# A change to a kernel

A Trainium2 kernel in raw Bass. Each change is traced through the code before it is run; then its result is given, and at the end why.

## The inputs

From the reference program:

~~~python
D_MODEL = 1024
BATCH = 1
SEQ = 1024
DEPTH = 1
GRID_W = 64
CTX_LEN = 256
MIX_WIDTH = D_MODEL
POOL_WIDTH = MIX_WIDTH // 2
S5_WIDTH = MIX_WIDTH - POOL_WIDTH
POOL_WINDOWS = (2, 4, 8, 16)
N_POOL_GROUPS = len(POOL_WINDOWS)
POOL_CH = POOL_WIDTH // N_POOL_GROUPS
S5_GROUP = 16
S5_GROUPS = S5_WIDTH // S5_GROUP
S5_STATE = 64
D_FF = 2816
N_MOD = 9
EPS = 1e-6
DT_MIN = 1e-3
DT_MAX = 1e-1
kernel_name = "hybrid_pool_s5_macaron_dit_layer"
_drawn_inputs = setup_inputs
def setup_inputs(seed: int = 0) -> dict:
    key = jax.random.key(seed)
    ks = jax.random.split(key, 24)
    f32 = jnp.float32
    D, F, G, P = D_MODEL, D_FF, S5_GROUPS, S5_STATE
    nrm = lambda k, shape, s: jax.random.normal(k, shape, f32) * s
    n_idx = jnp.arange(P, dtype=f32)
    log_dt = jax.random.uniform(ks[14], (DEPTH, 2, G), f32, math.log(DT_MIN), math.log(DT_MAX))
    return {
        "x": nrm(ks[0], (BATCH, SEQ, D), 1.0),
        "c": nrm(ks[1], (BATCH, D), 1.0),
        "ctx": nrm(ks[2], (BATCH, CTX_LEN, D), 1.0),
        "c_ctx": nrm(ks[3], (D,), 1.0),
        "norm_g": 1.0 + nrm(ks[4], (DEPTH, 3, D), 0.02),
        "w_ada": nrm(ks[5], (DEPTH, D, N_MOD * D), 0.5 * D ** -0.5),
        "b_ada": nrm(ks[6], (DEPTH, N_MOD * D), 0.01),
        "ffn_w1": nrm(ks[7], (DEPTH, 2, D, F), D ** -0.5),
        "ffn_w3": nrm(ks[8], (DEPTH, 2, D, F), D ** -0.5),
        "ffn_w2": nrm(ks[9], (DEPTH, 2, F, D), F ** -0.5),
        "w_in": nrm(ks[10], (DEPTH, D, MIX_WIDTH), D ** -0.5),
        "pool_w": nrm(ks[11], (DEPTH, N_POOL_GROUPS, POOL_CH, POOL_CH), POOL_CH ** -0.5),
        "pool_scale": 1.0 + nrm(ks[12], (DEPTH, POOL_WIDTH), 0.02),
        "s5_a_re": -0.5 + nrm(ks[13], (DEPTH, 2, G, P), 0.01),
        "s5_a_im": math.pi * n_idx + nrm(ks[15], (DEPTH, 2, G, P), 0.01),
        "s5_log_dt": log_dt,
        "s5_b_re": nrm(ks[16], (DEPTH, G, P, S5_GROUP), (2.0 * S5_GROUP) ** -0.5),
        "s5_b_im": nrm(ks[17], (DEPTH, G, P, S5_GROUP), (2.0 * S5_GROUP) ** -0.5),
        "s5_c_re": nrm(ks[18], (DEPTH, 2, G, S5_GROUP, P), (2.0 * P) ** -0.5),
        "s5_c_im": nrm(ks[19], (DEPTH, 2, G, S5_GROUP, P), (2.0 * P) ** -0.5),
        "s5_d": nrm(ks[20], (DEPTH, S5_WIDTH), 1.0),
        "s5_w_glu": nrm(ks[21], (DEPTH, S5_WIDTH, S5_WIDTH), S5_WIDTH ** -0.5),
        "w_out": nrm(ks[22], (DEPTH, MIX_WIDTH, D), MIX_WIDTH ** -0.5),
        "final_g": 1.0 + nrm(ks[23], (D,), 0.02),
    }
def setup_inputs(seed=0):
    import zlib
    import numpy as np
    out = dict(_drawn_inputs(seed))
    spreads = {}
    factors = {'ctx': 64.0,
     'c_ctx': 64.0,
     'norm_g': 8.0,
     'b_ada': 5.814,
     'pool_scale': 70.92,
     's5_a_re': 64.0,
     's5_a_im': 51.872,
     's5_log_dt': 63.64,
     's5_b_re': 64.0,
     's5_b_im': 64.0,
     's5_c_re': 64.0,
     's5_c_im': 64.0,
     'final_g': 25.312,
     's5_d': 3.399,
     's5_w_glu': 4.553}
    for name, (base, spread) in spreads.items():
        noise = np.random.default_rng([zlib.crc32(name.encode()), seed]).standard_normal(out[name].shape)
        drawn = base * np.exp(spread * noise) if base else spread * noise
        out[name] = __import__('jax').numpy.asarray(drawn.astype(out[name].dtype))
    for name, factor in factors.items():
        out[name] = (out[name] * factor).astype(out[name].dtype)
    return out
~~~

## The kernel

This version passes the check below. Parts that the changes do not touch are left out, as marked.

~~~python
from contextlib import ExitStack
import numpy as np
import concourse.bass as bass
from concourse import mybir
P = 128
F32 = mybir.dt.float32
F32R = mybir.dt.float32r
I32 = mybir.dt.int32
ALU = mybir.AluOpType
ACT = mybir.ActivationFunctionType
KB = 1024
D = 1024
DK = D // P
# ... lines 14 to 17 left out
FR = NF // NR
TB = 512
HALF = 512
GW = 64
GR = SEQ // GW
WINDOWS = (2, 4, 8, 16)
G, ST, GC = 32, 64, 16
T = 8
SCAN_STEPS = 8
NS = 4
V_POOL = 5
KL, KC = SEQ // T, CTX // T
EPS = 1e-6
SL = KL // NS
FIX = 16
S5_LOADS = 13
MAGIC = 12582912.0
# ... lines 35 to 39 left out
def hybrid_layer(nc, x, c, ctx_tok, c_ctx, norm_g, w_ada, b_ada, ffn_w1, ffn_w3, ffn_w2, w_in,
# ... lines 41 to 43 left out
    def at(name, shape, kb, dt=F32):
        return nc.alloc_sbuf_tensor_at(name, shape, dt, offset=base + int(kb * KB))
    xl = at("xl", [P, T, D], 0)
    gate = at("gate", [P, 2, D], 32)
    ident = at("ident", [P, P], 40)
# ... lines 49 to 51 left out
    gcol = at("gcol", [P, 5, DK], 41.53125)
    bcol = at("bcol", [P, 5, DK], 41.6875)
    ssq = at("ssq", [P, 4], 41.84375)
    rs = at("rs", [P, 6, 4], 41.875)
    gb = at("gb", [P, 3, DK], 207.75)
    xc = at("xc", [P, 2, D], 42)
    h_hi = at("h_hi", [P, DK, TB], 50, F32R)
    h_lo = at("h_lo", [P, DK, TB], 66, F32R)
# ... lines 60 to 67 left out
    xn = at("xn", [P, 4, D], 174)
    h32 = at("h32", [P, 2, TB], 190)
    sg = at("sg", [P, 2, TB], 194)
    a32 = at("a32", [P, 2, TB], 198)
    evt = at("evt", [P, 2, HALF], 202)
# ... lines 73 to 79 stand in the diff
    bn = at("bn", [P, 2, G, GC], 102)
    cn = at("cn", [P, 2, G, GC], 106)
    bb = at("bb", [P, 2, G, GC], 110)
    craw = at("craw", [P, 2, 4, P], 114)
    bf = at("bf", [P, 2, G, GC], 102)
# ... lines 85 to 101 stand in the diff
    dt2 = at("dt2", [G, 8, 2], 204.5)
    dt2i = at("dt2i", [G, 2], 204.75, I32)
    pt = at("pt", [P, 2, 4, G], 205)
# ... lines 105 to 109 left out
    S = at("S", [P, KL, 2, 2, 16], 126)
    Sc = at("Sc", [P, KC, 2, 2, 16], 42)
    scn = at("scn", [P, 2, 2, NS, 2, 16], 118)
# ... lines 113 to 120 stand in the diff
    Hk = at("Hk", [P, 2, G, KL], 174)
    bxa = at("bxa", [P, 23 * GW], 102)
    bxb = at("bxb", [P, 23 * GW], 108)
    y = at("y", [P, T, G * GC], 126)
# ... lines 125 to 131 left out
    w_dram = nc.dram_tensor("w_dram", [2, P, G, P], F32, kind="Internal").ap()
    k_dram = nc.dram_tensor("k_dram", [GC, G, 15 * GC], F32, kind="Internal").ap()
    a_dram = nc.dram_tensor("a_dram", [2, P, SL, G], F32, kind="Internal").ap()
    u_dram = nc.dram_tensor("u_dram", [4, P, CTX + SEQ], F32, kind="Internal").ap()
    xl_d = x.rearrange("o (k t) c -> k (o t) c", t=T)
# ... lines 137 to 143 left out
    BLOCKS = [dict(ffn=0, ctx=True, t0=0, gate=0), dict(ffn=0, ctx=False, t0=0, gate=1),
# ... lines 145 to 166 left out
    MIX = [dict(ctx=False, t0=0), dict(ctx=False, t0=4)]
# ... lines 168 to 179 left out
    ev = 0
# ... lines 181 to 190 left out
    PREPS = [dict(ctx=True, t0=0, col=0, ev=0), dict(ctx=False, t0=0, col=2, ev=0),
# ... lines 192 to 202 left out
        p["q0"] = tiles0
        tiles0 += p["nt"]
    Q_FINAL = tiles0
    AD = {0: [], 1: list(range(0, 10)), 2: list(range(10, 20)), 3: list(range(20, 24)), 4: []}
    AD_COLS, AD_GATE_MIX, AD_COLS2, AD_ALL = 8, 12, 20, 24
# ... lines 208 to 217 left out
    def mix_tile(tb, j, lo):
        if tb == 0:
            return (h_lo if lo else h_hi)[:, j, :]
# ... lines 221 to 226 stand in the diff
        def sem(name):
            return ctx.enter_context(nc.semaphore(name))
        ps = ctx.enter_context(nc.psum_tensor("ps", [P, 8, 512], F32))
        vec_ld, xc_ld, xl_ld, s5_ld, fg_ld = (sem(n) for n in ("vec_ld", "xc_ld", "xl_ld", "s5_ld", "fg_ld"))
        ada_ld = [sem(f"ada_ld{i}") for i in range(2)]
        ad_ld = [sem(f"ad_ld{i}") for i in range(2)]
        up_ld = [sem(f"up_ld{i}") for i in range(4)]
        dn_ld = [sem(f"dn_ld{i}") for i in range(4)]
        const_ok, vec_t, vec_ok, sil_ok = (sem(n) for n in ("const_ok", "vec_t", "vec_ok", "sil_ok"))
        dve_step, pool_step = sem("dve_step"), sem("pool_step")
        ang_ok, sin_ok, q4_ok, q4_t, q4_ev, ct_t, ct_ev = (
            sem(n) for n in ("ang_ok", "sin_ok", "q4_ok", "q4_t", "q4_ev", "ct_t", "ct_ev"))
        gb_ok, mod_t, mod_ev = sem("gb_ok"), sem("mod_t"), sem("mod_ev")
        ad_acc, ad_t, ad_ev = sem("ad_acc"), sem("ad_t"), sem("ad_ev")
        pw_ok, vp_v_ok, vd_ok, w_ok, bf_ok, vt_t, vt_ev, kt_t, kt_ev = (
            sem(n) for n in ("pw_ok", "vp_v_ok", "vd_ok", "w_ok", "bf_ok", "vt_t", "vt_ev", "kt_t", "kt_ev"))
        v_st, w_st, k_st, a_st, setup_ok = sem("v_st"), sem("w_st"), sem("k_st"), sem("a_st"), sem("setup_ok")
        sq_ok, rstd_ok, xn_ok, ht_ok, hhi_ok, h32_ok, hlo_ok = (
            sem(n) for n in ("sq_ok", "rstd_ok", "xn_ok", "ht_ok", "hhi_ok", "h32_ok", "hlo_ok"))
        up_hi_ok, up_lo_ok, up_used = sem("up_hi_ok"), sem("up_lo_ok"), sem("up_used")
        dn_hi_ok, dn_lo_ok, dn_used = sem("dn_hi_ok"), sem("dn_lo_ok"), sem("dn_used")
        silu_ok, prod_ok, ahi_ok, alo_ok = sem("silu_ok"), sem("prod_ok"), sem("ahi_ok"), sem("alo_ok")
        gated, added = sem("gated"), sem("added")
        pj_ev = sem("pj_ev")
        u_st = [sem(f"u_st{i}") for i in range(3)]
        u_ld, uc_ld, vt_ld, m_ld, w_ld, glu_ld, pws_ld = (
# ... lines 253 to 261 left out
        def _(sp):
            ld = sp.dma_start
# ... lines 264 to 270 left out
            for d in range(2):
                ld(dt2[:, 0, d:d + 1], s5_log_dt[0, d].rearrange("(g o) -> g o", o=1)).then_inc(s5_ld, 16)
                for i, src in enumerate((s5_b_re, s5_b_im)):
                    ld(bn[d * ST:(d + 1) * ST, i, :, :], src[0].rearrange("g p c -> p g c")).then_inc(s5_ld, 16)
                for i, src in enumerate((s5_c_re, s5_c_im)):
                    ld(craw[:, i, :, d * ST:(d + 1) * ST],
                       src[0, d].rearrange("(i g) c p -> (g c) i p", g=8)).then_inc(s5_ld, 16)
            ld(dm[:, :, :].rearrange("p g c -> p (g c)"), s5_d[0:1, :].broadcast_to([GC, G * GC])).then_inc(s5_ld, 16)
            ld(xc[:, :, :], xc_d).then_inc(xc_ld, 16)
            for q in range(6):
                if q >= 2:
                    sp.wait_ge(mod_t, q - 1)
                ld(ada[:, q % 2, :, :], ada_d[:, :, q * 512:(q + 1) * 512]).then_inc(ada_ld[q % 2], 16)
            def load_up(n):
                if n >= 4:
                    sp.wait_ge(up_lo_ok, n - 3)
                ld(up_raw[:, n % 4, :, :], up_src[n]).then_inc(up_ld[n % 4], 16)
            def load_dn(n):
                if n >= 4:
                    sp.wait_ge(dn_lo_ok, n - 3)
                ld(dn_raw[:, n % 4, :], dn_src[n]).then_inc(dn_ld[n % 4], 16)
            def load_ffn(b, transposed):
                for r in range(NR):
                    for u in range(2 * FR):
                        load_up(b["up0"] + r * 2 * FR + u)
                        if r == 0 and u % 2 == 1 and u // 2 < len(b["ad"]):
                            n = b["ad"][u // 2]
                            if u == 1:
                                sp.wait_ge(ht_ok, transposed)
                                sp.wait_ge(hlo_ok, transposed)
# ... lines 301 to 312 stand in the diff
            for n in range(UP_MIX, UP_F2 - 4):
                load_up(n)
            uc = u_dram[:, :, 0:CTX].rearrange("c (g i) (s k) -> s i (c g) k", i=GC, s=T)
            ul = u_dram[:, :, CTX:].rearrange("c (g i) (s k) -> s i (c g) k", i=GC, s=T)
            def store_u(i, n0, n1):
                ld(u_dram[:, :, n0:n1].rearrange("c p n -> p c n"), hs[:, :, n0:n1]).then_inc(u_st[i], 16)
            sp.wait_ge(pj_ev, 8)
            store_u(0, CTX, CTX + TB)
            sp.wait_ge(pj_ev, 12)
            store_u(1, 0, CTX)
            sp.wait_ge(u_st[0], 16)
            sp.wait_ge(dn_used, DN_MIX)
            for s in range(4):
                ld(U[s * GC:(s + 1) * GC, :, :], ul[s]).then_inc(u_ld, 16)
            sp.wait_ge(u_st[1], 16)
            for s in range(T):
                ld(Uc[s * GC:(s + 1) * GC, :, :], uc[s]).then_inc(uc_ld, 16)
            for n in range(UP_F2 - 4, UP_F2):
                load_up(n)
            sp.wait_ge(hlo_ok, 8 * 6)
            sp.wait_ge(added, MIX[0]["ev0"])
            ld(vt[:, :, :, :], v_dram).then_inc(vt_ld, 16)
            sp.wait_ge(pj_ev, 20)
            store_u(2, CTX + TB, CTX + 2 * TB)
            sp.wait_ge(u_st[2], 16)
            for s in range(4, T):
                ld(U[s * GC:(s + 1) * GC, :, :], ul[s]).then_inc(u_ld, 16)
            ld(pws[:, :, :], pool_w[0].rearrange("k c d -> c k d")).then_inc(pws_ld, 16)
            sp.wait_ge(up_used, UP_F2)
            for s in range(T):
                ld(M[s * GC:(s + 1) * GC, :, :], k_dram[:, :, (7 - s) * GC:(15 - s) * GC]).then_inc(m_ld, 16)
            ld(wy[1][:, :, :], w_dram[1]).then_inc(w_ld, 16)
            sp.wait_ge(gated, MIX[0]["ev0"])
            ld(a8re[:, :, :], a_dram[0]).then_inc(a8_ld, 16)
# ... lines 347 to 354 stand in the diff
                for u in range(16):
                    load_dn(mx["dn0"] + u)
            sp.wait_ge(m32_ok, 16)
            load_ffn(BLOCKS[3], 56)
            sp.wait_ge(gated, BLOCKS[3]["ev0"])
            ld(gate[:, 0, :], final_g.rearrange("(o n) -> o n", o=1).broadcast_to([P, D])).then_inc(fg_ld, 16)
            load_ffn(BLOCKS[4], 0)
            for t in range(T):
                sp.wait_ge(fin_ok, t + 1)
                ld(out_d[:, t, :], xl[:, t, :]).then_inc(out_st, 16)
            sp.wait_ge(out_st, 16 * T)
        @block.gpsimd
        def _(pool):
            gp = nc.gpsimd
            count = [0]
            def step(ins):
                count[0] += 1
                ins.then_inc(pool_step, 1)
                pool.wait_ge(pool_step, count[0])
# ... lines 374 to 388 left out
            def cmul(outr, outi, ar, ai, br, bi, ta, tb, neg=False):
                step(gp.tensor_tensor(ta, ar, br, ALU.mult))
                step(gp.tensor_tensor(tb, ai, bi, ALU.mult))
                step(gp.tensor_tensor(outr, ta, tb, ALU.add if neg else ALU.subtract))
                step(gp.tensor_tensor(ta, ar, bi, ALU.mult))
                step(gp.tensor_tensor(tb, ai, br, ALU.mult))
                step(gp.tensor_tensor(outi, ta, tb, ALU.subtract if neg else ALU.add))
# ... lines 396 to 411 left out
            gp.tensor_copy(pt[:, 0, 0, 0:1], pw[:, 0, 0, 0:1]).then_inc(pw_ok, 1)
# ... lines 413 to 415 left out
            gp.tensor_copy(pt[:, 0, 1, 0:1], pw[:, 0, 0, 0:1]).then_inc(vp_v_ok, 1)
            pool.wait_ge(ct_ev, 2)
# ... lines 418 to 420 left out
            step(gp.memset(bk[0:ST], 0.0))
            a8 = pw[:, 8, :, :].rearrange("p a (h g) -> p a h g", h=2)
            for i in range(2):
# ... lines 424 to 439 stand in the diff
            for gh in range(2):
                gs_ = slice(gh * 16, gh * 16 + 16)
                pool.wait_ge(vt_ev, 8 * (gh + 1))
                for i in range(2):
                    pool.dma_start(v_dram[:, i, gs_, :], vts[:, :, i, :]).then_inc(v_st, 16)
                pool.wait_ge(kt_ev, 16 * (gh + 1))
                step(gp.tensor_tensor(kp[:, :, 7, :], kp[:, :, 7, :], dm[:, gs_, :], ALU.add))
                pool.dma_start(k_dram[:, gs_, :], kp[:, :, :, :].rearrange("p g n c -> p g (n c)")).then_inc(k_st, 16)
# ... lines 448 to 455 stand in the diff
                        e = st["ev0"] + hh * nt + t
                        pool.wait_ge(gated, e + 1)
                        dst = xt(st, t)[:, (hh % 2) * HALF:(hh % 2 + 1) * HALF]
                        gp.tensor_tensor(dst, dst, evt[:, e % 2, :], ALU.add).then_inc(added, 1)
            for b in BLOCKS[:3]:
# ... lines 461 to 509 left out
        def _(act):
            sa = nc.scalar.activation
            def modulation(q):
                m, h = q // 2, q % 2
                act.wait_ge(mod_t, q + 1)
                if m == 1:
                    act.wait_ge(gb_ok, 1)
                for cond in range(2):
                    if m == 2:
                        ins = sa(gate[:, 1 - cond, h * 512:(h + 1) * 512], ps[:, 4 + 2 * (q % 2) + cond, :], ACT.Copy, scale=0.5)
                    else:
                        for j in range(4):
                            k = 4 * h + j
                            src = ps[:, 4 + 2 * (q % 2), 2 * j + cond:2 * j + cond + 1]
                            ins = mod_column(src, m, 2 * (1 - cond), k)
                ins.then_inc(mod_ev, 1)
# ... lines 526 to 531 left out
            def ad_evict(n):
# ... lines 533 to 538 left out
                for cond in range(2 if m < 5 else 1):
                    src = ps[:, 4 + 2 * (n % 2) + cond, :]
# ... lines 541 to 545 left out
                ins.then_inc(ad_ev, 1)
            def v_evict(gh):
                for i in range(8):
                    act.wait_ge(vt_t, gh * 8 + i + 1)
                    if gh and i == 0:
                        act.wait_ge(v_st, 32)
                    sa(vts[:, 2 * i:2 * i + 2, :, :].rearrange("p g a n -> p (g a n)"), ps[:, i % 2, :], ACT.Copy).then_inc(vt_ev, 1)
            def k_evict(gh):
                for i in range(16):
                    act.wait_ge(kt_t, gh * 16 + i + 1)
# ... lines 556 to 561 stand in the diff
            sa(scol[:, :, :].rearrange("p a k -> p (a k)"), vcol[:, 0:16], ACT.Silu).then_inc(sil_ok, 1)
# ... lines 563 to 568 stand in the diff
            sa(sm[:, 4, :], sm[:, 3, :], ACT.Sin).then_inc(sin_ok, 1)
            sa(sm[:, 5, :], sm[:, 3, :], ACT.Sin, scale=0.5).then_inc(sin_ok, 1)
            modulation(2)
# ... lines 572 to 577 stand in the diff
            k_evict(0)
            v_evict(1)
            k_evict(1)
            def conv_up(n):
# ... lines 582 to 584 left out
                sa(up_hi[:, n % 2], up_raw[:, n % 4], ACT.Copy).then_inc(up_hi_ok, 1)
            def conv_dn(n):
                act.wait_ge(dn_ld[n % 4], 16 * (n // 4 + 1))
# ... lines 588 to 611 stand in the diff
                u, dd, F = b["up0"], b["dn0"], b["F0"]
                for r in range(NR):
                    for f in range(FR):
# ... lines 615 to 620 left out
                        sa(sg[:, (F + f) % 2, 0:nk], ps[:, 4 * r + 2 * (f % 2), 0:nk], ACT.Silu).then_inc(silu_ok, 1)
                        fn[nxt[1][0]](nxt[1][1])
                        act.wait_ge(prod_ok, F + f + 1)
                        sa(a_hi[:, f, 0:nk], a32[:, (F + f) % 2, 0:nk], ACT.Copy).then_inc(ahi_ok, 1)
# ... lines 625 to 644 left out
            def final_squares(g4):
                for t in range(4):
                    if g4 == 0:
                        act.wait_ge(added, BLOCKS[4]["ev0"])
                        act.wait_ge(ht_ok, 64)
                        act.wait_ge(rstd_ok, len(PREPS))
                    else:
# ... lines 652 to 661 stand in the diff
            ffn(BLOCKS[1], PREPS[2], BLOCKS[2]["up0"])
            ffn(BLOCKS[2], PREPS[3], PROJ[0]["up0"])
            for pi, pr in enumerate(PROJ):
                if pi:
                    hi_of_h(PREPS[3 + pi], 0, 8)
# ... lines 667 to 672 left out
            for i in range(4):
                act.wait_ge(sc_t, i + 1)
                cc, gh = i // 2, i % 2
                src = ps[:, i, :].rearrange("p (g k) -> p k g", k=KC)
                sa(Sc[0:ST, :, gh, cc, :], src[0:ST], ACT.Copy)
                sa(Sc[ST:P, ::-1, gh, cc, :], src[ST:P], ACT.Copy).then_inc(sc_ev, 1)
            for i in range(16):
                act.wait_ge(sl_t, i + 1)
                cc, g4 = i % 2, i // 2
                src = ps[:, 4 + i % 4, :].rearrange("p (g k) -> p k g", k=KL)
# ... lines 683 to 687 left out
            def enter(gh, k0, k1):
                hs_ = slice(16 * gh, 16 * gh + 16)
                for a in range(2):
                    src = S[:, k0:k1, gh, a, :].rearrange("p k g -> p g k")
# ... lines 692 to 741 left out
        def _(dve):
            ve = nc.vector
            tt, ts, stt = ve.tensor_tensor, ve.tensor_scalar, ve.scalar_tensor_tensor
            count = [0]
            def step(ins):
                count[0] += 1
                ins.then_inc(dve_step, 1)
                dve.wait_ge(dve_step, count[0])
            def exp(dst, src, k, f, ki):
# ... lines 751 to 756 left out
                step(ve.tensor_copy(ki, k))
                step(ts(ki, ki, 23, None, ALU.logical_shift_left))
                step(ts(k, f, 1.0 / 5040, None, ALU.mult))
                for n in (720, 120, 24, 6, 2, 1):
# ... lines 761 to 766 stand in the diff
                          in1=vcol[:, 16 + 8 * n:24 + 8 * n], op0=ALU.add, op1=ALU.mult)
            ins.then_inc(gb_ok, 1)
            dve.wait_ge(s5_ld, 16 * S5_LOADS)
            are, aim = sm[:, 0, :], sm[:, 1, :]
# ... lines 771 to 781 left out
            ts(th, th, 1.0, None, ALU.mult).then_inc(ang_ok, 1)
# ... lines 783 to 798 left out
            step(tt(ta, ta, tb, ALU.add))
            step(tt(cr, ta, den, ALU.mult))
            step(tt(ta, ai, are, ALU.mult))
# ... lines 802 to 807 stand in the diff
                step(tt(outr, ta, tb, ALU.add if neg else ALU.subtract))
                step(tt(ta, ar, bi, ALU.mult))
                step(tt(tb, ai, br, ALU.mult))
                step(tt(outi, ta, tb, ALU.subtract if neg else ALU.add))
# ... lines 812 to 814 left out
            dve.wait_ge(ct_ev, 2)
# ... lines 816 to 819 left out
            ve.tensor_copy(dt2[:, 4, :], dt2[:, 1, :]).then_inc(vd_ok, 1)
# ... lines 821 to 823 left out
            ve.tensor_copy(dt2[:, 5, :], dt2[:, 1, :]).then_inc(w_ok, 1)
            def ad_sum(n, part, parts=4):
# ... lines 826 to 828 left out
                if part == 0:
                    dve.wait_ge(ad_ld[n % 2], 16 * (n // 2 + 1))
                    if n >= 2:
                        dve.wait_ge(ad_t, n - 1)
                each = len(ops) // parts
                for i in range(part * each, (part + 1) * each):
# ... lines 835 to 838 left out
                    else:
                        dve.wait_ge(dve_step, count[0] - 1)
                        ins = stt(out=a, in0=adx[:, n % 2, k, :], scalar=sc, in1=a, op0=ALU.mult, op1=ALU.add)
                    ins.then_inc(dve_step, 1)
                    count[0] += 1
# ... lines 844 to 890 stand in the diff
            def lo_dn(n):
                dve.wait_ge(dn_hi_ok, n + 1)
                tt(dn_lo[:, n % 2], dn_raw[:, n % 4], dn_hi[:, n % 2].bitcast(F32), ALU.subtract).then_inc(dn_lo_ok, 1)
            def gated_tile(e, t, g_row, hh, bank):
                if e >= 2:
                    dve.wait_ge(added, e - 1)
                tt(evt[:, e % 2, :], ps[:, bank + t, :], gate[:, g_row, hh * HALF:(hh + 1) * HALF], ALU.mult).then_inc(gated, 1)
            def ffn(b, prep, look):
                nt = 2 if b["ctx"] else 4
                nk = nt * P
                u, dd, F = b["up0"], b["dn0"], b["F0"]
                fn = {"u": lo_up, "d": lo_dn}
                for r in range(NR):
                    for f in range(FR):
                        nxt = [("u", u + 2 * f + 2), ("u", u + 2 * f + 3)] if f < FR - 1 else [("d", dd), ("d", dd + 1)]
                        fn[nxt[0][0]](nxt[0][1])
                        n = F + f
# ... lines 908 to 913 stand in the diff
                            dve.wait_ge(ahi_ok, n - 1)
                            dve.wait_ge(alo_ok, n - 1)
                        tt(a32[:, n % 2, 0:nk], sg[:, n % 2, 0:nk], ps[:, 4 * r + 2 * (f % 2) + 1, 0:nk], ALU.mult).then_inc(prod_ok, 1)
                        if ad is not None:
# ... lines 918 to 922 left out
                        tt(a_lo[:, f, 0:nk], a32[:, n % 2, 0:nk], a_hi[:, f, 0:nk].bitcast(F32), ALU.subtract).then_inc(alo_ok, 1)
# ... lines 924 to 927 left out
                        if r == 1 and prep is None and f == 6:
                            final_scale(0)
                    for i in range(2 * FR):
                        if i in (FR - 1, 2 * FR - 1):
# ... lines 932 to 937 stand in the diff
                                gated_tile(e0 + t, t, b["gate"], hh, 4 * bank_set(r, hh))
                                if t == nt // 2 - 1:
                                    if i == FR - 1:
# ... lines 941 to 956 left out
            def final_scale(g4):
                rstd(len(PREPS) + g4, 4, Q_FINAL + 4 * (g4 + 1))
                dve.wait_ge(fg_ld, 16)
# ... lines 960 to 968 stand in the diff
            ffn(BLOCKS[1], PREPS[2], BLOCKS[2]["up0"])
            ffn(BLOCKS[2], PREPS[3], PROJ[0]["up0"])
            for pi, pr in enumerate(PROJ):
                if pi:
                    split_h(PREPS[3 + pi], 0, 8)
                for j, mt in enumerate(pr["tiles"]):
# ... lines 975 to 978 left out
                    src = ps[:, 4 + j % 4, :]
                    if pr["ctx"]:
                        ve.tensor_copy(hs[:, mt - 4, 0:CTX].rearrange("p (s i k) -> p s i k", s=4, i=2),
                                       src[:, 0:CTX].rearrange("p (i k s) -> p s i k", s=4, i=2)).then_inc(pj_ev, 1)
# ... lines 983 to 1079 left out
            for i in range(32):
                if i % 8 == 7:
                    mx, hh = MIX[i // 16], (i // 8) % 2
# ... lines 1083 to 1101 left out
        def _(pe):
            mm = nc.tensor.matmul
            tr = nc.tensor.transpose
# ... lines 1105 to 1113 left out
            def modulation(q):
                m = q // 2
                pe.wait_ge(ada_ld[q % 2], 16 * (q // 2 + 1))
                if q >= 2:
                    pe.wait_ge(mod_ev, q - 1)
                if m == 2:
                    for cond in range(2):
                        o = ps[:, 4 + 2 * (q % 2) + cond, :]
                        for k in range(DK):
                            mm(o, scol[:, cond, k:k + 1].broadcast_to([P, P]), ada[:, q % 2, k, :], start=k == 0, stop=False)
                        for j in range(4):
                            bc = 44 + 4 * q + j
                            ins = mm(o[:, j * P:(j + 1) * P], vcol[:, bc:bc + 1].broadcast_to([P, P]), ident[:, :], start=False, stop=j == 3)
                else:
                    for j in range(4):
                        for k in range(DK):
                            ins = mm(ps[:, 4 + 2 * (q % 2), 2 * j:2 * j + 2], ada[:, q % 2, k, j * P:(j + 1) * P], scol[:, :, k],
                                     start=k == 0, stop=k == DK - 1)
                ins.then_inc(mod_t, 1)
            def ad_columns(n):
                m = 3 + n // 4
                pe.wait_ge(ad_acc, n + 1)
                if n >= 2:
                    pe.wait_ge(ad_ev, n - 1)
                for cond in range(2 if m < 5 else 1):
                    o = ps[:, 4 + 2 * (n % 2) + cond, :]
                    sums = [acc[:, n % 2, cond, :]] if m < 5 else [acc[:, n % 2, i, :] for i in range(2)]
                    if m % 3 == 2:
                        for i, a in enumerate(sums):
                            mm(o[:, 0:256], ones[:, :], a, start=i == 0, stop=False)
                        for j in range(2):
                            bc = 44 + 24 + 2 * n + j
                            ins = mm(o[:, j * P:(j + 1) * P], vcol[:, bc:bc + 1].broadcast_to([P, P]), ident[:, :], start=False, stop=j == 1)
                    else:
                        for j in range(2):
                            for i, a in enumerate(sums):
                                ins = mm(o[:, j:j + 1], a[:, j * P:(j + 1) * P], ones[:, 0:1], start=i == 0, stop=i == len(sums) - 1)
                ins.then_inc(ad_t, 1)
            pe.wait_ge(sil_ok, 1)
            for q in range(3):
                modulation(q)
            pe.wait_ge(q4_ok, 1)
# ... lines 1156 to 1163 stand in the diff
                for i in range(8):
                    n = gh * 8 + i
# ... lines 1166 to 1173 stand in the diff
                                     vn[:, a, 16 * gh + 2 * i + g2].rearrange("p s c -> p (s c)"), ident[:, :])
                    ins.then_inc(vt_t, 1)
            def responses(gh):
                pe.wait_ge(w_ok, 1)
                pe.wait_ge(bf_ok, 1)
                for i in range(16):
# ... lines 1180 to 1187 stand in the diff
                        mm(o[:, 0:7 * GC], bk[:, a, g, :], w[a][:, GC:], start=a == 0, stop=a == 1)
                    for a in range(2):
                        mm(o[:, 7 * GC:8 * GC], bb[:, a, g, :], cn[:, a, g, :], start=a == 0, stop=a == 1)
                    for a in range(2):
                        ins = mm(o[:, 8 * GC:15 * GC], bf[:, a, g, :], w[a][:, 0:7 * GC], start=a == 0, stop=a == 1)
                    ins.then_inc(kt_t, 1)
# ... lines 1194 to 1196 left out
            def transposes(p, k0):
                if k0 == 0:
                    pe.wait_ge(xn_ok, p["q0"] + p["nt"])
                for k in range(k0, k0 + 4):
                    n = 8 * p["n"] + k
                    if n >= 4:
                        pe.wait_ge(h32_ok, n - 3)
                    for t in range(p["nt"]):
                        ins = tr(ps[:, k % 4, t * P:(t + 1) * P], xn[:, t, k * P:(k + 1) * P], ident[:, :])
                    ins.then_inc(ht_ok, 1)
# ... lines 1207 to 1219 left out
            def ffn(b, prep, own):
                nt = 2 if b["ctx"] else 4
                nk = nt * P
                u, dd, F = b["up0"], b["dn0"], b["F0"]
                for r in range(NR):
# ... lines 1225 to 1241 left out
                    for hh in range(2):
# ... lines 1243 to 1251 left out
                        for k in range(FR):
# ... lines 1253 to 1260 left out
                            if r == 1 and hh == 1 and prep is not None and k in (2, 6):
                                if k == 2:
                                    pe.wait_ge(gated, e0)
                                transposes(prep, 0 if k == 2 else 4)
                    u += 2 * FR
# ... lines 1266 to 1273 stand in the diff
            pe.wait_ge(gated, MIX[0]["ev0"])
            done = 0
            for pi, pr in enumerate(PROJ):
                prep = PREPS[3 + pi]
                nk = prep["nt"] * P
# ... lines 1279 to 1287 left out
            pe.wait_ge(uc_ld, 16 * T)
# ... lines 1289 to 1381 left out
~~~

## The check

Each version is built for the chip and then run in the instruction-level simulator with its race detector on. The run must end, and the outputs must be finite and agree with the reference within bounds. A version can fail by a data race, a semaphore race, a deadlock, NaN or inf, wrong values, a read of memory that it has not written, or a refusal by the build. The simulator fills memory that was never written with NaN and refuses most reads of bytes that still belong to an earlier tile. The race detector takes semaphore waits and drains, with what follows from them, as order. Queue order serves between TensorE's matmuls and transposes, except in the row-tile case below; on another engine it does not order a compute instruction's write after an earlier compute instruction's read, whatever the distance. It also counts as data races, when nothing orders them, two engines on one PSUM bank and 32-partition quadrant, reads included; two matmuls from different row tiles of one tiling mode into one bank and quadrant; and two Pool instructions in which different Q7 cores both read or both write the same 16 partitions, the cores being counted from each operand's start partition. A wait on an engine's compute instruction covers its earlier compute instructions. Most reads of SBUF or PSUM bytes last written under another tensor's name are refused, padding included.

## Change 1, to the kernel above

~~~diff
--- before.py
+++ after.py
@@ -73,7 +73,8 @@
     h32f = at("fgrow", [P, D], 50)[:, :]
     adx = at("adx", [P, 2, DK, 256], 174)
     acc = at("acc", [P, 2, 2, 256], 190)
-    ada = at("ada", [P, 2, DK, 512], 50)
+    ada = at("ada", [P, 2, DK, 512], 158)
+    xn0 = at("xn0", [P, 2, D], 86)
     inv_r = at("inv_r", [P, 4, GR], 206)
     inv_c = at("inv_c", [P, 4, GW], 206.25)
     abar = at("abar", [P, 2, 2, 2, 16], 207.25)
@@ -85,17 +86,17 @@
     bk = at("bk", [P, 2, G, GC], 114)
     t1 = at("t1", [P, 2, G, GC], 118)
     t3 = at("t3", [P, 2, G, GC], 82)
-    vn = at("vn", [P, 2, G, T, GC], 122)
-    vts = at("vts", [P, 16, 2, P], 154)
+    vn = at("vn", [P, 2, G, T, GC], 126)
+    vts = at("vts", [P, 16, 2, P], 158)
     wn = at("wn", [P, 2, G, T, GC], 0)
-    pwx = at("pwx", [P, 2, SL, G], 86)
-    ptx = at("ptx", [P, 2, SL // 2, G], 94)
-    kp = at("kp", [GC, 16, 15, GC], 170)
-    dm = at("dm", [GC, G, GC], 186)
-    sm = at("sm", [G, 16, P], 188)
-    pw = at("pw", [P, 9, 2, G], 196)
-    pwv = at("pwv", [P, T, 2, G], 199)
-    pww = at("pww", [P, T, 2, G], 201)
+    pwx = at("pwx", [P, 2, SL, G], 0)
+    ptx = at("ptx", [P, 2, SL // 2, G], 8)
+    kp = at("kp", [GC, 16, 15, GC], 174)
+    dm = at("dm", [GC, G, GC], 122)
+    sm = at("sm", [G, 16, P], 190)
+    pw = at("pw", [P, 9, 2, G], 198)
+    pwv = at("pwv", [P, T, 2, G], 96)
+    pww = at("pww", [P, T, 2, G], 94)
     q4t = at("q4t", [P, 4, G], 203)
     smi = at("smi", [G, P], 203.5, I32)
     vecrow = at("vecrow", [116, P], 204)
@@ -113,8 +114,8 @@
     a8re = at("a8re", [P, SL, G], 36)
     a8im = at("a8im", [P, SL, G], 122)
     fm = at("fm", [P, 2, 2, FIX, 2, 16], 42)
-    fc = at("fc", [P, NS - 1, 2, 2, 16], 114)
-    fe = at("fe", [P, 2, 2, 2, 16], 115)
+    fc = at("fc", [P, NS - 1, 2, 2, 16], 118)
+    fe = at("fe", [P, 2, 2, 2, 16], 119)
     pws = at("pws", [P, 4, P], 120)
     M = at("M", [P, G, P], 50)
     wy = [at("wy_re", [P, G, P], 102), at("wy_im", [P, G, P], 66)]
@@ -221,6 +222,8 @@
         if j < 4:
             return (mp_lo if lo else mp_hi)[:, j, :]
         return (ms_lo if lo else ms_hi)[:, j - 4, :]
+    def xnt(prep, t):
+        return xn0[:, t, :] if prep["n"] == 0 else xn[:, t, :]
     def xt(st, t):
         return xc[:, t, :] if st["ctx"] else xl[:, st["t0"] + t, :]
     with ExitStack() as ctx:
@@ -301,12 +304,14 @@
                             if n >= 2:
                                 sp.wait_ge(ad_acc, n - 1)
                             ld(adx[:, n % 2, :, :], ada_d[:, :, 3 * D + n * 256:3 * D + (n + 1) * 256]).then_inc(ad_ld[n % 2], 16)
+                    if b is BLOCKS[0] and r == 0:
+                        sp.wait_ge(setup_ok, 1)
                     for u in range(2 * FR):
                         load_dn(b["dn0"] + r * 2 * FR + u)
-            sp.wait_ge(w_st, 32)
-            sp.wait_ge(kt_t, 32)
-            ld(xl[:, :, :], xl_d).then_inc(xl_ld, 16)
-            sp.wait_ge(setup_ok, 1)
+                    if b is BLOCKS[0] and r == 0:
+                        sp.wait_ge(a_st, 32)
+                        ld(xl[:, :, :], xl_d).then_inc(xl_ld, 16)
+            sp.wait_ge(vt_t, 16)
             load_ffn(BLOCKS[0], 8)
             load_ffn(BLOCKS[1], 16)
             load_ffn(BLOCKS[2], 24)
@@ -347,8 +352,8 @@
             sp.wait_ge(sc_t, 4)
             ld(a8im[:, :, :], a_dram[1]).then_inc(a8_ld, 16)
             sp.wait_ge(pool_ok, 4)
+            ld(wy[0][:, :, :], w_dram[0]).then_inc(w_ld, 16)
             sp.wait_ge(fix_step, fix_done(len(FIXES) - 1))
-            ld(wy[0][:, :, :], w_dram[0]).then_inc(w_ld, 16)
             ld(wglu[:, :, :], s5_w_glu[0].rearrange("(k p) n -> p k n", p=P)).then_inc(glu_ld, 16)
             sp.wait_ge(y_t, 8)
             for mx in MIX:
@@ -424,16 +429,6 @@
                 step(gp.tensor_copy(abar[:, :, 0, i, :], a8[:, 0]))
             step(gp.tensor_copy(abar[:, :, 1, 0, :], a8[:, 1]))
             gp.tensor_scalar(abar[:, :, 1, 1, :], a8[:, 1], -1.0, None, ALU.mult).then_inc(bf_ok, 1)
-            step(gp.tensor_copy(pwx[:, :, 0, :], pw[:, 8, :, :]))
-            n = 1
-            while n < SL:
-                def last(i):
-                    return pwx[:, i, n - 1, :].unsqueeze(1).broadcast_to([P, n, G])
-                cmul(pwx[:, 0, n:2 * n, :], pwx[:, 1, n:2 * n, :], pwx[:, 0, 0:n, :], pwx[:, 1, 0:n, :],
-                     last(0), last(1), ptx[:, 0, 0:n, :], ptx[:, 1, 0:n, :])
-                n *= 2
-            for i in range(2):
-                pool.dma_start(a_dram[i], pwx[:, i]).then_inc(a_st, 16)
             pool.wait_ge(w_ok, 1)
             for i in range(2):
                 pool.dma_start(w_dram[i], wn[:, i].rearrange("p g t c -> p g (t c)")).then_inc(w_st, 16)
@@ -448,8 +443,19 @@
             pool.wait_ge(v_st, 64)
             pool.wait_ge(w_st, 32)
             pool.wait_ge(k_st, 32)
+            gp.tensor_copy(pt[:, 0, 0, 1:2], pw[:, 0, 0, 0:1]).then_inc(setup_ok, 1)
+            for i in range(2):
+                step(gp.tensor_copy(pwx[:, i, 0, :].rearrange("p (h g) -> p h g", h=2), abar[:, :, i, 0, :]))
+            n = 1
+            while n < SL:
+                def last(i):
+                    return pwx[:, i, n - 1, :].unsqueeze(1).broadcast_to([P, n, G])
+                cmul(pwx[:, 0, n:2 * n, :], pwx[:, 1, n:2 * n, :], pwx[:, 0, 0:n, :], pwx[:, 1, 0:n, :],
+                     last(0), last(1), ptx[:, 0, 0:n, :], ptx[:, 1, 0:n, :])
+                n *= 2
+            for i in range(2):
+                pool.dma_start(a_dram[i], pwx[:, i]).then_inc(a_st, 16)
             pool.wait_ge(a_st, 32)
-            gp.tensor_copy(pt[:, 0, 0, 1:2], pw[:, 0, 0, 0:1]).then_inc(setup_ok, 1)
             def add_tiles(st, nt, halves):
                 for hh in range(halves):
                     for t in range(nt):
@@ -556,6 +562,24 @@
                     if gh and i == 0:
                         act.wait_ge(k_st, 16)
                     sa(kp[:, i, :, :].rearrange("p n c -> p (n c)"), ps[0:GC, 2 + i % 2, 0:15 * GC], ACT.Copy).then_inc(kt_ev, 1)
+            def squares(p):
+                if p["ev"]:
+                    act.wait_ge(added, p["ev"])
+                if p["n"] == 1:
+                    act.wait_ge(xl_ld, 16)
+                if p["ads"]:
+                    act.wait_ge(ad_acc, p["ads"])
+                for t in range(p["nt"]):
+                    q = p["q0"] + t
+                    if p["n"] >= 1:
+                        act.wait_ge(ht_ok, 8 * p["n"])
+                        act.wait_ge(rstd_ok, p["n"])
+                    sa(xnt(p, t), xt(p, t), ACT.Square, accum_out=ssq[:, t:t + 1]).then_inc(sq_ok, 1)
+            def hi_of_h(p, k0, k1):
+                nk = p["nt"] * P
+                for k in range(k0, k1):
+                    act.wait_ge(h32_ok, 8 * p["n"] + k + 1)
+                    sa(h_hi[:, k, 0:nk], h32[:, k % 2, 0:nk], ACT.Copy).then_inc(hhi_ok, 1)
             act.wait_ge(vec_t, 1)
             sa(vcol[:, :], ps[:, 0, 0:116], ACT.Copy).then_inc(vec_ok, 1)
             act.wait_ge(vec_ok, 1)
@@ -563,6 +587,8 @@
             for i in range(2):
                 act.wait_ge(ct_t, i + 1)
                 sa(cn[:, i].rearrange("p g c -> p (g c)"), ps[:, 1 + i, :], ACT.Copy, scale=1.0 - 2.0 * i).then_inc(ct_ev, 1)
+            act.wait_ge(xc_ld, 16)
+            squares(PREPS[0])
             modulation(0)
             modulation(1)
             act.wait_ge(ang_ok, 1)
@@ -572,6 +598,7 @@
             modulation(3)
             act.wait_ge(q4_t, 1)
             sa(q4t[:, :, :], ps[:, 3, 0:4 * G].rearrange("p (a g) -> p a g", a=4), ACT.Copy).then_inc(q4_ev, 1)
+            hi_of_h(PREPS[0], 0, 8)
             for q in range(4, 6):
                 modulation(q)
             v_evict(0)
@@ -588,24 +615,6 @@
                 if n >= 2:
                     act.wait_ge(dn_used, n - 1)
                 sa(dn_hi[:, n % 2], dn_raw[:, n % 4], ACT.Copy).then_inc(dn_hi_ok, 1)
-            def squares(p):
-                if p["ev"]:
-                    act.wait_ge(added, p["ev"])
-                if p["n"] == 1:
-                    act.wait_ge(xl_ld, 16)
-                if p["ads"]:
-                    act.wait_ge(ad_acc, p["ads"])
-                for t in range(p["nt"]):
-                    q = p["q0"] + t
-                    if p["n"] >= 1:
-                        act.wait_ge(ht_ok, 8 * p["n"])
-                        act.wait_ge(rstd_ok, p["n"])
-                    sa(xn[:, t, :], xt(p, t), ACT.Square, accum_out=ssq[:, t:t + 1]).then_inc(sq_ok, 1)
-            def hi_of_h(p, k0, k1):
-                nk = p["nt"] * P
-                for k in range(k0, k1):
-                    act.wait_ge(h32_ok, 8 * p["n"] + k + 1)
-                    sa(h_hi[:, k, 0:nk], h32[:, k % 2, 0:nk], ACT.Copy).then_inc(hhi_ok, 1)
             def ffn(b, prep, look):
                 nt = 2 if b["ctx"] else 4
                 nk = nt * P
@@ -652,10 +661,8 @@
                         act.wait_ge(added, EV_END - 3 + t)
                         act.wait_ge(rstd_ok, len(PREPS) + 1)
                     sa(xn[:, t, :], xl[:, 4 * g4 + t, :], ACT.Square, accum_out=ssq[:, t:t + 1]).then_inc(sq_ok, 1)
-            act.wait_ge(setup_ok, 1)
-            act.wait_ge(xc_ld, 16)
-            squares(PREPS[0])
-            hi_of_h(PREPS[0], 0, 8)
+            act.wait_ge(bf_ok, 1)
+            act.wait_ge(w_ok, 1)
             conv_up(0)
             conv_up(1)
             ffn(BLOCKS[0], PREPS[1], BLOCKS[1]["up0"])
@@ -761,6 +768,48 @@
                     step(stt(out=k, in0=k, scalar=1.0 / n, in1=f, op0=ALU.add, op1=ALU.mult))
                 step(ts(k, k, 1.0, None, ALU.add))
                 step(tt(dst, k, ki.bitcast(F32), ALU.mult))
+            def rstd(n, nt, last):
+                v, r, a, b_ = (rs[:, i, 0:nt] for i in range(4))
+                ri = rs[:, 4, 0:nt].bitcast(I32)
+                dve.wait_ge(sq_ok, last)
+                step(ts(v, ssq[:, 0:nt], 1.0 / D, EPS, ALU.mult, ALU.add))
+                step(ts(ri, v.bitcast(I32), 1, None, ALU.logical_shift_right))
+                step(ve.tensor_copy(a, ri))
+                step(ts(a, a, -1.0, float(0x5f3759df), ALU.mult, ALU.add))
+                step(ve.tensor_copy(ri, a))
+                step(ve.tensor_copy(r, ri.bitcast(F32)))
+                for it in range(4):
+                    step(tt(a, r, r, ALU.mult))
+                    step(tt(a, a, v, ALU.mult))
+                    step(ts(a, a, -0.5, 1.5, ALU.mult, ALU.add))
+                    if it < 3:
+                        step(tt(r, r, a, ALU.mult))
+                    else:
+                        tt(rs[:, 5, 0:nt], r, a, ALU.mult).then_inc(rstd_ok, 1)
+                        dve.wait_ge(rstd_ok, n + 1)
+            def normalise(p):
+                rstd(p["n"], p["nt"], p["q0"] + p["nt"])
+                for t in range(p["nt"]):
+                    ts(xnt(p, t), xt(p, t), rs[:, 5, t:t + 1], None, ALU.mult).then_inc(xn_ok, 1)
+            def split_h(p, k0, k1):
+                nk = p["nt"] * P
+                if k0 == 0 and p["n"] >= 2:
+                    dve.wait_ge(ad_t, p["ads"])
+                if k0 == 0 and p["n"] >= 3:
+                    dve.wait_ge(ad_ev, AD_COLS if p["n"] < 6 else AD_COLS2)
+                def low(k):
+                    dve.wait_ge(hhi_ok, 8 * p["n"] + k + 1)
+                    tt(h_lo[:, k, 0:nk], h32[:, k % 2, 0:nk], h_hi[:, k, 0:nk].bitcast(F32), ALU.subtract).then_inc(hlo_ok, 1)
+                for k in range(k0, k1):
+                    dve.wait_ge(ht_ok, 8 * p["n"] + k + 1)
+                    if 8 * p["n"] + k >= 2:
+                        dve.wait_ge(hlo_ok, 8 * p["n"] + k - 1)
+                    src = ps[:, k // 2, (k % 2) * nk:(k % 2 + 1) * nk] if p["n"] == 0 else ps[:, k % 4, 0:nk]
+                    ts(h32[:, k % 2, 0:nk], src, gcol[:, p["col"], k:k + 1], bcol[:, p["col"], k:k + 1],
+                       ALU.mult, ALU.add).then_inc(h32_ok, 1)
+                    if k > k0:
+                        low(k - 1)
+                low(k1 - 1)
             dve.wait_ge(vec_ok, 1)
             for n in range(3):
                 ins = stt(out=gb[:, n, :], in0=vcol[:, 44 + 8 * (3 * n + 1):44 + 8 * (3 * n + 2)], scalar=1.0,
@@ -802,6 +851,11 @@
             step(tt(tb, nr, aim, ALU.mult))
             step(tt(ta, ta, tb, ALU.subtract))
             tt(ci, ta, den, ALU.mult).then_inc(q4_ok, 1)
+            normalise(PREPS[0])
+            dve.wait_ge(mod_ev, 4)
+            dve.wait_ge(q4_t, 1)
+            dve.wait_ge(ht_ok, 8)
+            split_h(PREPS[0], 0, 8)
             def cmul(outr, outi, ar, ai, br, bi, ta, tb, neg=False):
                 step(tt(ta, ar, br, ALU.mult))
                 step(tt(tb, ai, bi, ALU.mult))
@@ -844,47 +898,6 @@
                 if part == parts - 1:
                     dve.wait_ge(dve_step, count[0])
                     ve.tensor_copy(rs[:, 3, 0:1], ssq[:, 0:1]).then_inc(ad_acc, 1)
-            def rstd(n, nt, last):
-                v, r, a, b_ = (rs[:, i, 0:nt] for i in range(4))
-                ri = rs[:, 4, 0:nt].bitcast(I32)
-                dve.wait_ge(sq_ok, last)
-                step(ts(v, ssq[:, 0:nt], 1.0 / D, EPS, ALU.mult, ALU.add))
-                step(ts(ri, v.bitcast(I32), 1, None, ALU.logical_shift_right))
-                step(ve.tensor_copy(a, ri))
-                step(ts(a, a, -1.0, float(0x5f3759df), ALU.mult, ALU.add))
-                step(ve.tensor_copy(ri, a))
-                step(ve.tensor_copy(r, ri.bitcast(F32)))
-                for it in range(4):
-                    step(tt(a, r, r, ALU.mult))
-                    step(tt(a, a, v, ALU.mult))
-                    step(ts(a, a, -0.5, 1.5, ALU.mult, ALU.add))
-                    if it < 3:
-                        step(tt(r, r, a, ALU.mult))
-                    else:
-                        tt(rs[:, 5, 0:nt], r, a, ALU.mult).then_inc(rstd_ok, 1)
-                        dve.wait_ge(rstd_ok, n + 1)
-            def normalise(p):
-                rstd(p["n"], p["nt"], p["q0"] + p["nt"])
-                for t in range(p["nt"]):
-                    ts(xn[:, t, :], xt(p, t), rs[:, 5, t:t + 1], None, ALU.mult).then_inc(xn_ok, 1)
-            def split_h(p, k0, k1):
-                nk = p["nt"] * P
-                if k0 == 0 and p["n"] >= 2:
-                    dve.wait_ge(ad_t, p["ads"])
-                if k0 == 0 and p["n"] >= 3:
-                    dve.wait_ge(ad_ev, AD_COLS if p["n"] < 6 else AD_COLS2)
-                def low(k):
-                    dve.wait_ge(hhi_ok, 8 * p["n"] + k + 1)
-                    tt(h_lo[:, k, 0:nk], h32[:, k % 2, 0:nk], h_hi[:, k, 0:nk].bitcast(F32), ALU.subtract).then_inc(hlo_ok, 1)
-                for k in range(k0, k1):
-                    dve.wait_ge(ht_ok, 8 * p["n"] + k + 1)
-                    if 8 * p["n"] + k >= 2:
-                        dve.wait_ge(hlo_ok, 8 * p["n"] + k - 1)
-                    ts(h32[:, k % 2, 0:nk], ps[:, k % 4, 0:nk], gcol[:, p["col"], k:k + 1], bcol[:, p["col"], k:k + 1],
-                       ALU.mult, ALU.add).then_inc(h32_ok, 1)
-                    if k > k0:
-                        low(k - 1)
-                low(k1 - 1)
             def lo_up(n):
                 dve.wait_ge(up_hi_ok, n + 1)
                 tt(up_lo[:, n % 2], up_raw[:, n % 4], up_hi[:, n % 2].bitcast(F32), ALU.subtract).then_inc(up_lo_ok, 1)
@@ -908,6 +921,8 @@
                         ad = b["ad"][f] if r == 0 and f < len(b["ad"]) else None
                         if ad is not None:
                             ad_sum(ad, 0)
+                        if n == FR - 2:
+                            dve.wait_ge(setup_ok, 1)
                         dve.wait_ge(silu_ok, n + 1)
                         dve.wait_ge(up_used, u + 2 * f + 2)
                         if n >= 2:
@@ -932,6 +947,8 @@
                             hh = i // FR
                             e0 = b["ev0"] + (2 * r + hh) * nt
                             dve.wait_ge(dn_used, dd + i + 1)
+                            if b is BLOCKS[0] and r == 0 and hh == 0:
+                                dve.wait_ge(setup_ok, 1)
                             if b is BLOCKS[3] and r == 0 and hh == 0:
                                 dve.wait_ge(ad_ev, AD_ALL)
                             for t in range(nt):
@@ -960,9 +977,7 @@
                 for t in range(4):
                     tl = xl[:, 4 * g4 + t, :]
                     stt(out=tl, in0=tl, scalar=rs[:, 5, t:t + 1], in1=gate[:, 0, :], op0=ALU.mult, op1=ALU.mult).then_inc(fin_ok, 1)
-            dve.wait_ge(mod_ev, 4)
-            normalise(PREPS[0])
-            split_h(PREPS[0], 0, 8)
+            dve.wait_ge(bf_ok, 1)
             lo_up(0)
             lo_up(1)
             ffn(BLOCKS[0], PREPS[1], BLOCKS[1]["up0"])
@@ -1156,8 +1171,16 @@
             for i in range(4):
                 ins = tr(ps[:, 3, i * G:(i + 1) * G], sm[:, 9 + i, :], ident[0:G, 0:G])
             ins.then_inc(q4_t, 1)
-            for q in range(3, 6):
-                modulation(q)
+            modulation(3)
+            pe.wait_ge(xn_ok, 2)
+            pe.wait_ge(ct_ev, 2)
+            pe.wait_ge(q4_ev, 1)
+            for k in range(DK):
+                for t in range(2):
+                    ins = tr(ps[:, k // 2, (2 * (k % 2) + t) * P:(2 * (k % 2) + t + 1) * P], xn0[:, t, k * P:(k + 1) * P], ident[:, :])
+                ins.then_inc(ht_ok, 1)
+            modulation(4)
+            modulation(5)
             def v_transposes(gh):
                 pe.wait_ge(vp_v_ok, 1)
                 pe.wait_ge(vd_ok, 1)
@@ -1166,8 +1189,7 @@
                     if n >= 2:
                         pe.wait_ge(vt_ev, n - 1)
                     elif n == 0:
-                        pe.wait_ge(vec_ok, 1)
-                        pe.wait_ge(ct_ev, 2)
+                        pe.wait_ge(h32_ok, 8)
                     for g2 in range(2):
                         for a in range(2):
                             ins = tr(ps[:, i % 2, (2 * g2 + a) * P:(2 * g2 + a + 1) * P],
@@ -1180,8 +1202,6 @@
                     n, g = gh * 16 + i, gh * 16 + i
                     if n >= 2:
                         pe.wait_ge(kt_ev, n - 1)
-                    elif n == 0:
-                        pe.wait_ge(q4_ev, 1)
                     o = ps[0:GC, 2 + i % 2, :]
                     w = [wn[:, a, g].rearrange("p t c -> p (t c)") for a in range(2)]
                     for a in range(2):
@@ -1266,8 +1286,6 @@
                     dd += 2 * FR
                     F += FR
             pe.wait_ge(kt_ev, 32)
-            transposes(PREPS[0], 0)
-            transposes(PREPS[0], 4)
             ffn(BLOCKS[0], PREPS[1], PREPS[0])
             ffn(BLOCKS[1], PREPS[2], PREPS[1])
             ffn(BLOCKS[2], PREPS[3], PREPS[2])
~~~

### Trace

1. The diff, in order.
- Map: ada 50→158 (32 KiB, to 190), new xn0 at 86 (8 KiB, to 94), vn 126, vts 158, pwx 0, ptx 8, kp 174, dm 122, sm 190, pw 198, pwv 96, pww 94.
- Later map: fc 118, fe 119. New helper `xnt`.
- SP: FFN loads start at `vt_t` 16; first down loads wait `setup_ok`; xl loads after `a_st` 32. The wy[0] load moves above the `fix_step` wait.
- Pool: the pwx powers move behind `setup_ok`, seeded from abar.
- ACT: squares and hi_of_h move up; the `setup_ok` wait gives way to `bf_ok` and `w_ok`.
- DVE: rstd, normalise and split_h move up; `bf_ok` precedes lo_up; `setup_ok` waits appear at `n == FR - 2` and at the first gated tile.
- PE: prep 0 transposes go into banks 0 to 3 between modulation(3) and (4); the later pair and two waits are removed.

2. Does the early transpose collide in PSUM? For k=0..7 the bank is k//2 and the columns are (2*(k%2)+t)*128, so k=7,t=1 is bank 3, columns 384 to 511. The pieces are disjoint. Bank 0 was read by ACT for vcol and banks 1, 2 for cn; `ct_ev` 2 covers these ACT reads, including the earlier vcol read. Bank 3's q4t read is covered by `q4_ev` 1. Modulation uses banks 4 to 7. DVE waits `ht_ok` 8 before its first read, so PE is out of these banks. `src` columns (k%2)*256 match nk=256. Then `h32_ok` 8 holds v_transposes n=0, and responses follow on the same PE queue after that wait. These banks close.

3. Is there a cycle? DVE finishes `q4_ok`, and normalise needs `sq_ok` 2, which ACT issues before modulation(0) with only `xc_ld`. PE then gets `xn_ok` 2. DVE wants `mod_ev` 4; ACT does modulation(2) and (3) before hi_of_h, and PE issues modulation(3) before its `xn_ok` wait. SP's ada loads q=4, 5 need `mod_t` 3 and 4, both earlier. The hi_of_h and split_h pair advances k by k: `h32_ok` 1, `hhi_ok` 1, `h32_ok` 2, `hlo_ok` 1, up to 8. No cycle.

4. Who owns h32 (190 to 194) when split_h writes it? It lies over sm rows 0 to 7 on partitions 0 to 31. Rows 9 to 12 are at 194.5 KiB and up, read by PE before `q4_t`. ACT's Sin reads of row 3 signal `sin_ok`; ACT's q4t copy comes after them. The printed writes reach 190 to 191 and 192 to 193, rows 0, 1, 4 and 5. DVE's own earlier reads there precede the `q4_ok` result. Row 4's Sin writes belong to the angle work before `q4_ok`; the exact consuming line is left out. Nothing printed here fails.

5. ada against vts and kp: ada spans 158 to 190, vts 158 to 174, kp 174 to 189. ACT writes vts only after modulation(5), which waits `mod_t` 6, so PE has read ada fully. k_evict follows on the same engine after that wait. Both close. vn at 126 to 158 ends exactly where ada begins.

6. pwx and ptx at 0 to 12 lie over wn (0 to 32). Pool waits `w_st` 32 for the stores. PE also reads wn in responses; Pool has waited `kt_ev` 32. The xl load waits `a_st` 32, so the stores from pwx are done. The seed reads abar at 207.25, [P,2,2,2,16] = 512 bytes, ending at 207.75 where gb begins. abar index 0 holds a8 for both copies, so the seed value equals the old one. This closes too.

7. Now pw. It is [P,9,2,32], 2304 bytes, at 198 to 200.25. The a32 buffer is at 198 to 202, with a32[:,0] at 198 to 200 and a32[:,1] at 200 to 202. Until now DVE reached the FFN only through SP's loads behind `setup_ok`; that gate is gone for the up loads. Which pw reads come late on Pool? The a8 reads of row 8 (200 to 200.25) feed abar and end with `bf_ok`, which DVE waits. One read remains: `gp.tensor_copy(pt[:, 0, 0, 1:2], pw[:, 0, 0, 0:1]).then_inc(setup_ok, 1)`. It comes after `v_st` 64, `w_st` 32 and `k_st` 32, and reads 4 bytes per partition at 198.0 KiB.

8. When does DVE write there? In BLOCKS[0], f=0, n=0: `tt(a32[:, n % 2, 0:nk], ...)` with nk=256 writes 198 to 199 KiB. That contains the four bytes. The new guard is `if n == FR - 2`. With 2816/128 = 22 tiles and evidently two rounds (a32's source bank `4 * r` fits only r=0, 1 in eight banks), FR = 11, so it fires at n=9. For n=0, 2, 4, 6 and 8 the same bytes are written without it. Even a different printed round count would leave n=0 unguarded unless FR were 2.

9. Does another chain put the Pool read first? DVE waits `bf_ok` 1 (before the read), `up_hi_ok`, `silu_ok` 1, `up_used` 2. The n=0 trip has no n>=2 waits, and AD[0] is empty. SP issued the up loads after `vt_t` 16, and its `setup_ok` wait sits after all r=0 up loads. ACT waits `bf_ok`, `w_ok`, `kt_t`. PE waits `kt_ev` 32, which is ACT's increment. Pool also waits `kt_ev` 32, but then performs the kp add, the k_dram store and the `k_st` wait before the pw read. Nothing flows from that read to DVE before n=9. The two paths fork at `kt_ev` and never join before the write.

10. How would it show? Pool's path after the fork is one small add and a DMA with about 2 µs of fixed cost by the Trainium skill's "DMA: Bandwidth & Descriptors" page. DVE's path needs the first hi/lo matmul groups and a Silu. Either order is possible; read first is plausible, leaving valid data but an unordered read and write. A late read would hold a32's bytes instead.

11. Other places. evt (202 to 206) covers pt at 205 and q4t; its first gated tile now waits `setup_ok`. The dm buffer at 122 to 124 is read by Pool before `setup_ok`; the a_hi and a_lo addresses are left out, so the n=9 guard's coverage of it cannot be tested. fc and fe move by 4 KiB; the lines using them are left out, as are those behind the moved wy[0] load.

12. Weighing: the PSUM reuse and engine cycles close. The pw read at 198 KiB against the a32 write at n=0 is unordered on every schedule, so the race detector is expected to report it in the first FFN block. A refused read of a32's bytes is the lesser possibility. The forecast is a data race.

Verdict before the run: it fails with a data race (chance of passing: 7 in 100).

### Result

The version failed with a data race.

~~~text
RaceCondition: Single-core race (core 0)
WRITE(a32_74) without proper synchronization with prior op READ(pw_100) which is Pool instruction #151, but this WRITE is only synchronized with Pool instructions through #145.
Prior Instruction I-1502 :  PL TensorCopy wait:S[k_st]>=32 out=[dt.float32@pt_108_set+1:[[256, 128], [1, 1]]] in=[dt.float32@pw_100_set:[[576, 128], [1, 1]]]  update:S[setup_ok]++1
Current Instruction I-4914 : DVE TensorTensor wait:S[up_used]>=2 out=[dt.float32@a32_74_set:[[1024, 128], [1, 256]]] in=[dt.float32@sg_73_set:[[1024, 128], [1, 256]], dt.float32@ps_set+512:[[4096, 128], [1, 256]]] op=AluOpType.mult  update:S[prod_ok]++1
~~~

## Trying a fix

Steps 7 to 9 already found this fault: the Pool read of `pw` at `setup_ok` against the DVE write of `a32` after `up_used` 2. The source value is only a token, so the repair reads `abar`, which `a32` does not cover, and adds no wait.

~~~diff
--- before.py
+++ after.py
@@ -444,5 +444,5 @@
             pool.wait_ge(w_st, 32)
             pool.wait_ge(k_st, 32)
-            gp.tensor_copy(pt[:, 0, 0, 1:2], pw[:, 0, 0, 0:1]).then_inc(setup_ok, 1)
+            gp.tensor_copy(pt[:, 0, 0, 1:2], abar[:, 0, 0, 0, 0:1]).then_inc(setup_ok, 1)
             for i in range(2):
                 step(gp.tensor_copy(pwx[:, i, 0, :].rearrange("p (h g) -> p h g", h=2), abar[:, :, i, 0, :]))
~~~

`abar` is written by Pool before `bf_ok`, and at 207.25 KiB it lies outside `a32` and `evt`. The `pt` write at 205 stays before the gated tile, which waits `setup_ok`. No count or space changes. The remaining risk is a hidden second fault: `fc` and `fe` now lie over `scn` at 118, the `wy[0]` load moved earlier, and the lines that use them are left out. A pass is somewhat likelier than not. Chance of passing: 69 in 100.

The patched version passed the check.

The run confirms that moving the token's source off `pw` is enough; the patched version was not run on a chip. The patch cures the fault: the overlapped read is gone, no order is added and nothing of the change is given up. That the source value is "only a token" was partly a guess, since lines that use `pt` are left out. The pass met no fault over `scn` or the moved `wy[0]` load. The printed lines show no further place to mend.

## Why change 1 failed

The check's text gives the rule: a write needs order after another engine's earlier read of the same bytes, by semaphore waits or drains and what follows from them. Before the change, `act.wait_ge(setup_ok, 1)` ahead of the squares and SP's `setup_ok` wait ahead of the FFN loads gave it.

On a chip a late copy would only put the later buffer's bytes into a marker. The patched version passes with a value of `abar` there: this pair troubles the checker only.

The trace in hindsight. The forecast was right; steps 7 to 9 decided it. Step 1 is false in "two waits are removed": three PE wait lines go, `vec_ok`, `ct_ev` 2 and `q4_ev`, and the last two reappear before the transposes. Step 7 is false in "only through SP's loads behind `setup_ok`": ACT also waited for `setup_ok` before its squares, which DVE's normalise needed. Step 8's FR = 11 was inferred, since the lines that set NF and NR are left out, though the n=0 finding needs only FR other than 2. The failure left the doubts of steps 4 and 11 open; the patched version, which keeps those lines, passed the check.

To carry over. When a change narrows a global setup wait or moves buffers, list every remaining read and write of the old tenant, including dummy copies that only carry a semaphore, and check each against the new tenant's writes, from trip zero on.
